# A change to a kernel

A Trainium2 kernel in Tile. Each change is traced through the code before it is run; then its result is given, and at the end why.

## The inputs

From the reference program:

~~~python
D_MODEL = 1024
BATCH = 1
SEQ = 256
DEPTH = 2
N_META = 16
CHUNK = 128
PAD = CHUNK
ROPE_THETA = 10000.0
EPS = 1e-6
LB_FLOOR = 1e-30
RET_HEADS = 4
RET_DK = 128
RET_DV = 256
HG_HEADS = 8
HG_DK = 128
HG_DV = 128
DA_HEADS = 8
DA_DH = 64
DA_DV = 2 * DA_DH
N_BRANCH = 3
BRANCH_WIDTH = 1024
D_FF = 2816
CONV_W = 3
Q_BLOCK = 128
MASK_VALUE = -1e30
RET_QK_W = RET_HEADS * RET_DK
RET_V_W = RET_HEADS * RET_DV
HG_K_W = HG_HEADS * HG_DK
HG_V_W = HG_HEADS * HG_DV
DA_QK_W = DA_HEADS * 2 * DA_DH
DA_V_W = DA_HEADS * DA_DV
IN_SPLITS = (RET_QK_W, RET_QK_W, RET_V_W, RET_V_W, HG_K_W, HG_K_W, HG_V_W, HG_V_W, DA_QK_W, DA_QK_W, DA_V_W, N_BRANCH * D_MODEL)
IN_WIDTH = sum(IN_SPLITS)
F32 = jnp.float32
kernel_name = 'hybrid_retention_hgrn2_diffattn_block'
_drawn_inputs = setup_inputs
def setup_inputs(seed: int = 0) -> dict:
    key = jax.random.key(seed)
    ks = jax.random.split(key, 16)
    def nrm(k, shape, scale):
        return jax.random.normal(k, shape, F32) * scale
    return {
        'x': nrm(ks[0], (BATCH, SEQ, D_MODEL), 1.0),
        'meta': nrm(ks[1], (N_META, D_MODEL), 1.0),
        'norm_mix_g': 1.0 + nrm(ks[2], (DEPTH, D_MODEL), 0.02),
        'w_in': nrm(ks[3], (DEPTH, D_MODEL, IN_WIDTH), D_MODEL ** -0.5),
        'w_branch': nrm(ks[4], (DEPTH, N_BRANCH, BRANCH_WIDTH, D_MODEL), BRANCH_WIDTH ** -0.5),
        'w_out': nrm(ks[5], (DEPTH, D_MODEL, D_MODEL), D_MODEL ** -0.5),
        'hg_lb': nrm(ks[6], (DEPTH, HG_K_W), 0.1),
        'da_lambda': nrm(ks[7], (DEPTH, 4, DA_DH), 0.1),
        'da_subln_g': 1.0 + nrm(ks[8], (DEPTH, DA_DV), 0.02),
        'norm_ffn_g': 1.0 + nrm(ks[9], (DEPTH, D_MODEL), 0.02),
        'w_ffn_in': nrm(ks[10], (DEPTH, D_MODEL, 2 * D_FF), D_MODEL ** -0.5),
        'ffn_conv_w': nrm(ks[11], (DEPTH, CONV_W, 2 * D_FF), CONV_W ** -0.5),
        'ffn_conv_b': nrm(ks[12], (DEPTH, 2 * D_FF), 0.01),
        'w_ffn_out': nrm(ks[13], (DEPTH, D_FF, D_MODEL), D_FF ** -0.5),
        'norm_final_g': 1.0 + nrm(ks[14], (D_MODEL,), 0.02),
    }
def setup_inputs(seed=0):
    import zlib
    import numpy as np
    out = dict(_drawn_inputs(seed))
    spreads = {}
    factors = {'da_subln_g': 4.753,
     'norm_ffn_g': 2.723,
     'ffn_conv_b': 5.683,
     'norm_final_g': 8.311,
     'hg_lb': 8.0}
    for name, (base, spread) in spreads.items():
        noise = np.random.default_rng([zlib.crc32(name.encode()), seed]).standard_normal(out[name].shape)
        drawn = base * np.exp(spread * noise) if base else spread * noise
        out[name] = __import__('jax').numpy.asarray(drawn.astype(out[name].dtype))
    for name, factor in factors.items():
        out[name] = (out[name] * factor).astype(out[name].dtype)
    return out
~~~

## The kernel

This version passes the check below. Parts that the changes do not touch are left out, as marked.

~~~python
import bisect
import heapq
import math
from contextlib import ExitStack
import numpy as np
import concourse.bass as bass
import concourse.tile as tile
from concourse import mybir
from concourse.bass_isa import ReduceOp
F32 = mybir.dt.float32
F32R = mybir.dt.float32r
U8 = mybir.dt.uint8
U16 = mybir.dt.uint16
AF = mybir.ActivationFunctionType
ALU = mybir.AluOpType
PSUM = bass.MemoryType.PSUM
ADD, SUB, MUL = ALU.add, ALU.subtract, ALU.mult
P = 128
DEPTH = 2
META = 16
SEQ = 256
T = META + SEQ
D = 1024
KD = D // P
FF = 2816
FK = FF // P
EPS = 1e-6
THETA = 10000.0
RET_HEADS, RET_DK = 4, 128
DA_DH = 64
MASKED = -1e30
LEVELS = (64, 32, 16, 8, 4, 2, 1)
TAIL = T - 2 * P
BANK = 512
CHUNK_TILES = 8
SLOTS = 14
RAWS, ROUNDED = 7, 5
LEAD = 6.0
MARGIN = 12.0
EARLY = 12.0
DEFER = 4
WARM = 11
MARKS = "+!*"
LATE = 3
ASIDE, LATER = 8, 6.0
AROUND = FK - 2
HOLD, PULL = 3.0, 8.0
SAFE = 1.0
SURE = 0.3
URGENT = 3
BASE = {"rq": 0, "rk": 4, "rv": 8, "rg": 16, "hq": 24, "hf": 32, "hi": 40, "hg": 48,
        "dq": 56, "dk": 64, "dv": 72, "m0": 80, "m1": 88, "m2": 96}
def _pairs(name, lo, hi):
    return [(name, j) for j in range(lo, hi)]
ORDER = (
# ... lines 56 to 74 left out
def _ktiles(name):
    return FK if name == "fo" else KD
def _ks(name):
    ks = list(range(_ktiles(name)))
    if name in BASE or name == "fi":
        return ks
    blocks = [ks[i : i + 4][::-1] for i in range(0, len(ks), 4)]
    if name == "wo":
        blocks[-1] = [5, 4, 7, 6]
    return sum(blocks, [])
# ... lines 85 to 106 left out
STREAM = sum(2 * _ktiles(n) for n, _ in ORDER if n[0] not in MARKS)
T0 = META - 2
FULL = ("rk", "rv", "hf", "hi", "dk", "dv")
def _moving(x, t0=0):
    return x.rearrange("p (two t) -> p t two", two=2)[:, t0 // 2 :, :]
def _stored(x, t0=0):
    if len(x.shape) == 2:
        return x.rearrange("p (two t) -> p two t", two=2)[:, :, t0 // 2 :]
    return x.rearrange("p a (two t) -> p a two t", two=2)[:, :, :, t0 // 2 :]
def _in_order(x):
    if len(x.shape) == 2:
        return x.rearrange("p (t two) -> p two t", two=2)
    return x.rearrange("p a (t two) -> p a two t", two=2)
def _took(columns):
    return max(0.1117, columns / 2400 + 0.0025)
def _rope_perm(d):
    out = []
    for q in range(d // 32):
        out += list(range(16 * q, 16 * q + 16))
        out += list(range(d // 2 + 16 * q, d // 2 + 16 * q + 16))
    return np.array(out)
def _columns(name, tile_):
    c = np.arange(tile_ * P, (tile_ + 1) * P)
    if name in ("rq", "rk"):
        return c[_rope_perm(128)]
    if name in ("dq", "dk"):
        p = _rope_perm(64)
        return c[np.concatenate([p, 64 + p])]
    return c
# ... lines 136 to 158 left out
def _rope_tables(d, reps):
    f = np.float32
    inv = f(THETA) ** (-np.arange(0, d, 2, dtype=f) / f(d))
    ang = np.arange(T, dtype=f)[None, :] * inv[:, None].astype(f)
    cos, sin = np.cos(ang).astype(f), np.sin(ang).astype(f)
    perm = _rope_perm(d)
    c = np.concatenate([cos, cos])[perm]
    s = np.concatenate([-sin, sin])[perm]
    return np.tile(c, (reps, 1)), np.tile(s, (reps, 1))
C_COS_R, C_SIN_R, C_COS_D, C_SIN_D, C_MASK, C_IDENT, C_OWN, C_DECT, C_FIRST, C_SUM, C_MAP, C_END = \
    np.cumsum([0, T, T, T, T, T, P, P, P, 4 * META, 4 * META, 2]).tolist()
def _constants():
# ... lines 171 to 177 left out
    lg = np.log1p(-np.exp2(-5.0 - np.arange(RET_HEADS, dtype=f))).astype(f)
    def decay(keys, queries):
        gap = (queries[None, :] - keys[:, None]).astype(f)
        d = np.exp(lg[None, :, None] * np.maximum(gap, 0)[:, None, :]) * f(RET_DK ** -0.5)
        return np.where(gap[:, None, :] >= 0, d, 0).astype(f)
# ... lines 183 to 188 left out
    hd, m, q = k[:, None] // (2 * META), k[:, None] // META % 2, k[:, None] % META
    to, key = k[None, : 4 * META] // META, k[None, : 4 * META] % META
    c[:, C_FIRST:C_SUM] = np.where((hd == to) & (key <= q), 0.0, MASKED)
    c[:, C_SUM:C_MAP] = (hd == to) & (key == q)
    c[:, C_MAP:] = np.concatenate([m == 0, m == 1], axis=1)
    def level(s, keys, queries):
        q, key = np.arange(queries)[None, :], np.arange(keys)[:, None]
        return ((key // (2 * s) == q // s) & (key % (2 * s) < s)).astype(f)
    def odd(keys, queries):
        return (np.arange(keys)[:, None] == 2 * np.arange(queries)[None, :] + 1).astype(f)
    def even(keys, queries):
        return (np.arange(keys)[:, None] == np.arange(queries)[None, :] // 2 * 2).astype(f)
    lev = np.zeros((P, 2 * 64 + 192), f)
    block = [level(s, 32, 16) for s in LEVELS[2:6]] + [odd(32, 16), even(32, 32)]
    lev[:, :112] = np.tile(np.concatenate(block, axis=1), (4, 1))
# ... lines 204 to 206 left out
S_GM, S_GF, S_LB, S_SUB, S_CW, S_CB, S_END = np.cumsum(
    [0, DEPTH * KD, DEPTH * KD, DEPTH * 8, DEPTH, DEPTH * 3 * 2 * FK, DEPTH * 2 * FK]).tolist()
L_LAM, L_END = 5 * 64, 5 * 64 + DEPTH * 4 * DA_DH
def _small(norm_mix_g, norm_ffn_g, hg_lb, da_subln_g, ffn_conv_w, ffn_conv_b):
    def feat(a):
        a = a.reshape(-1, a.shape[-1] // P, P)
        return a.transpose(2, 0, 1).reshape(P, -1)
    parts = [feat(norm_mix_g), feat(norm_ffn_g), feat(hg_lb), feat(da_subln_g),
             feat(ffn_conv_w), feat(ffn_conv_b)]
    return np.ascontiguousarray(np.concatenate(parts, axis=1))
# ... lines 217 to 231 left out
    def __init__(self, engine, run, cost, key, func):
        self.engine, self.run, self.cost, self.key, self.func = engine, run, cost, key, func
        self.tiles, self.need, self.after, self.then, self.ready, self.fed, self.due = set(), 0, [], [], 0.0, 0.0, math.inf
class _Plan:
    LAG = {"pe": 0.20, "act": 0.13, "dve": 0.12, "pool": 0.15, "sp": 2.0}
    SAME = {"pe": 0.0, "act": 0.13, "dve": 0.12, "pool": 0.1, "sp": 0.0}
    FREE = 0.05
    SHARE = 0.35
    RELOAD = 8.0
    SWITCH = 1.3
    SETS = {AF.Exp: "le", AF.Ln: "le", AF.Silu: "silu", AF.Sigmoid: "sigmoid"}
    def __init__(self, tc):
        self.tc, self.nc = tc, tc.nc
        self.ops, self.seen, self.tag, self.room, self.same = [], {}, {}, {}, {}
        self.key = 0.0
        self.group = None
        self.psum = set()
        self.main = []
    def tile(self, pool, shape, dtype, tag, bufs, name):
        t = pool.tile(shape, dtype, tag=tag, name=name, bufs=bufs)
        n = t.tensor.name
        self.seen[n] = []
        if tag in ("main", "bank", "acc"):
            self.psum.add(n)
        self.tag[n] = tag
        self.room[tag] = bufs
        return t
    def own(self, *aps):
        name = aps[0].tensor.name
        self.seen[name] = []
        for ap in aps:
            self.same[ap.tensor.name] = name
    def _span(self, ap):
        step = ap.ap[0][0]
        lo = ap.offset % step
        hi = lo + 1 + sum((n - 1) * abs(s) for s, n in ap.ap[1:])
        if ap.tensor.name in self.psum:
            lo, hi = lo // BANK * BANK, -(-hi // BANK) * BANK
        if ap.dtype == U16:
            lo, hi = lo / 2, hi / 2
        return self.same.get(ap.tensor.name, ap.tensor.name), lo, hi
# ... lines 273 to 299 left out
    def hold(self, *tiles):
        for t in tiles:
            self.ops[-1].tiles.add(t.tensor.name)
    def queue(self, first, last):
        first.need += 1
        last.then.append(first)
    def in_turn(self, ops):
        taken, last = {}, {}
        for op in ops:
            for n in sorted(op.tiles):
                tag = self.tag[n]
                if n in taken:
                    self.queue(op, taken[n])
                    continue
                taken[n] = op
                if last.get(tag, op) is not op:
                    self.queue(op, last[tag])
                last[tag] = op
    def spread(self, ops, a, b):
        total = sum(o.cost + 0.25 for o in ops)
        at = 0.0
        for o in ops:
            o.key = a + (b - a) * at / total
            at += o.cost + 0.25
# ... lines 324 to 342 left out
        def push(op):
            nonlocal count
            count += 1
            heapq.heappush(later[op.engine], (op.ready, count, op))
# ... lines 347 to 349 left out
        def start(op, t):
            want = {}
            for n in op.tiles:
                if n not in held:
                    want[self.tag[n]] = want.get(self.tag[n], 0) + 1
            op.room = 0.0
            for tag, k in want.items():
                if len(free[tag]) < k:
                    return None
                op.room = max(op.room, sorted(free[tag])[k - 1])
            return max(t, op.room)
        def rank(op, t):
            if op.engine == "pe" and op not in mains:
                if max(op.fed, op.room) + SAFE > t:
                    return math.inf
                return op.key - PULL if beside and op.fed + SURE <= t else op.key + HOLD
            if op.due - reached < URGENT:
                return op.due - 1000.0
            late = 8.0 if op.func in self.SETS and self.SETS[op.func] != tables else 0.0
            return op.key + late
# ... lines 370 to 443 left out
    def issue(self):
        order = [None] + self.order()
        with self.tc.manual_schedule():
            for op in order:
                if op is None:
                    self.nc.scalar.preload_act_table_set("natural_log_exp_and_others")
                else:
                    op.run()
class _Engine:
    def __init__(self, plan, engine, name, fixed, each):
        self.plan, self.engine, self.name, self.fixed, self.each = plan, engine, name, fixed, each
# ... lines 455 to 489 left out
class _Weights:
    def __init__(self, plan, w, act, dve, sp):
# ... lines 492 to 495 left out
        nc.alloc_sbuf_tensor("weights", [P, (RAWS + ROUNDED) * CHUNK_TILES * P], F32)
        base = nc.sbuf_base - (RAWS + ROUNDED) * size
        def place(name, i, dt):
            t = nc.alloc_sbuf_tensor_at(name, [P, CHUNK_TILES * P], dt, offset=base + i * size)
            return t.ap()
# ... lines 501 to 526 left out
    def chunk(self):
        for _ in range(CHUNK_TILES):
            self.next()
        return self.cut
def build(tc, a, depth=DEPTH, probe=None):
    with ExitStack() as ctx:
        plan = _Plan(tc)
        _trace(ctx, tc, plan, a, depth, probe or {})
        plan.issue()
    return plan
def _trace(ctx, tc, plan, a, depth, probe):
# ... lines 538 to 545 left out
    cp = ctx.enter_context(tc.tile_pool(name="cp", bufs=1))
    sp = ctx.enter_context(tc.tile_pool(name="sp", bufs=SLOTS))
    gp = ctx.enter_context(tc.tile_pool(name="gp", bufs=3))
    tp = ctx.enter_context(tc.tile_pool(name="tp", bufs=2))
    mp = ctx.enter_context(tc.tile_pool(name="mp", bufs=2, space=PSUM))
    bp = ctx.enter_context(tc.tile_pool(name="bp", bufs=2, space=PSUM))
    serial = [0]
    def new(pool_, shape, dt, tag, bufs, name):
        serial[0] += 1
        return plan.tile(pool_, shape, dt, tag, bufs, f"{name}_{serial[0]}")
    def fixed(shape, name, dt=F32):
        return new(cp, shape, dt, name, 1, name)
    def slot(name, dt=F32):
        return new(sp, [P, 4 * T], dt, "slot", SLOTS, name)
    def slot4(name, dt=F32):
        return slot(name, dt).rearrange("p (a t) -> p a t", a=4)
    def gate_tile(name):
        return new(gp, [P, KD, T], F32, "gate", 3, name)
    def temp(cols, tag, bufs=2):
        return new(tp, [P, cols], F32, tag, bufs, tag)
    def temp2(tag, bufs=2):
        return temp(2 * T, tag, bufs).rearrange("p (a t) -> p a t", a=2)
    def bank(name):
        return new(bp, [P, 512], F32, "bank", 2, name)
    def acc_bank(name):
        return new(bp, [P, 512], F32, "acc", 2, name)
    def tt(out, x, y, op):
        dve.tensor_tensor(out=out, in0=x, in1=y, op=op)
    def stt(out, x, s, y, op0, op1):
        dve.scalar_tensor_tensor(out=out, in0=x, scalar=s, in1=y, op0=op0, op1=op1)
    def ts(out, x, s1, s2, op0, op1=ALU.bypass):
        dve.tensor_scalar(out=out, in0=x, scalar1=s1, scalar2=s2, op0=op0, op1=op1)
    def pair(t, n=2):
        return t.unsqueeze(1).to_broadcast([t.shape[0], n, t.shape[1]])
    def note(name, t):
        if name in probe:
            sync.dma_start(probe[name], t)
# ... lines 583 to 601 left out
    plan.key = 18.0 + EARLY
    dve.tensor_copy(masks, once[:, :L_LAM])
    plan.key = -5.0
    def ones(value, name):
        t = fixed([P, P], name)
        pool.memset(t, value)
        return t
# ... lines 609 to 619 left out
    def x_tile(k, folded):
        return tuple(t[:, k % 4, :] for t in xs[1 if k >= 4 else 2 if folded else 0])
# ... lines 622 to 624 left out
    def lambda_init(li):
        return 0.8 - 0.6 * math.exp(-0.3 * li)
    def parameters():
# ... lines 628 to 633 left out
        tt(sm, e[:, 0], e[:, 1], ADD)
        dve.reciprocal(sm, sm)
        tt(e, e, pair(sm), MUL)
        tt(lbp[:, 0], e[:, 0], e[:, 0], SUB)
# ... lines 638 to 644 left out
        tt(pr, lp[:, :, 0, :], lp[:, :, 1, :], MUL)
        dve.tensor_reduce(out=sl, in_=pr, axis=mybir.AxisListType.X, op=ADD)
        act.activation(sl, sl, AF.Exp)
        for li in range(DEPTH):
# ... lines 649 to 653 left out
    def rsqrt(out, ms, scale=1.0):
        act.activation(out, ms, AF.Ln, bias=eps, scale=scale)
        act.activation(out, out, AF.Exp, scale=-0.5)
    class Norm:
        def __init__(self, g, first=0, adds=dve):
            self.g, self.first, self.adds = g, first, adds
            self.acc = temp2("sum", 1)[:, :, first:]
            self.rest = None
            self.folded = False
            self.pairs = 0
        def take(self, ks):
            for k in ks:
                hi, lo = (_stored(t) for t in x_tile(k, False))
                x = _in_order(h[:, k, :])
                act.activation(hi, x, AF.Identity, scale=self.g[:, k : k + 1])
                stt(lo, x, self.g[:, k : k + 1], hi.bitcast(F32), MUL, SUB)
        def square(self, ks):
            x = h[:, ks[0] : ks[-1] + 1, self.first :]
            if ks[0] == 0:
                act.activation(self.acc, x, AF.Square)
                return
            sq = temp2("two_c", 1)[:, : len(ks), self.first :]
            act.activation(sq, x, AF.Square)
            if ks[-1] == KD - 1 and len(ks) == 1:
                self.rest = sq[:, 0, :]
            else:
                acc = self.acc[:, : len(ks), :]
                self.adds.tensor_tensor(out=acc, in0=acc, in1=sq, op=ADD)
        def mean(self):
            tt(self.acc[:, 0, :], self.acc[:, 0, :], self.acc[:, 1, :], ADD)
            if self.adds is pool:
                self.ps = bank("ms")[:, self.first : T]
                pe.matmul(self.ps, ones_d, self.acc[:, 0, :], start=True, stop=True)
        def finish(self):
            if self.rest is None:
                self.mean()
            else:
                tt(self.acc[:, 0, :], self.acc[:, 0, :], self.rest, ADD)
            if self.adds is pool:
                rsqrt(rstd[:, self.first :], self.ps)
                return
            total = self.acc[:, 1, :]
            pool.partition_all_reduce(total, self.acc[:, 0, :], P, ReduceOp.add)
            rsqrt(rstd[:, self.first :], total, 1.0 / D)
# ... lines 698 to 713 left out
    def le_set():
        silus = [op for op in plan.ops if op.func == AF.Silu]
        op = plan.add("act", None, 0.0, [], [], AF.Ln)
        for before in silus:
            plan.queue(op, before)
    clock = [0.0]
    ahead = []
    def products(xs, name, j, t0=0):
# ... lines 722 to 725 left out
        tiles = turns.pop(0)
        main = lambda: new(mp, [P, 2, 512], F32, "main", 2, "main")[:, :, t0:T]
        if name == "fi" and j < AROUND and j % 2:
            ps = {j: [bank("fi")[:, t0:T], acc_bank("fi")[:, t0:T]]}
# ... lines 730 to 743 left out
            def run(o=to[i, f], wh=wh, wl=wl, hi=hi, lo=lo, first=not begun, last=left[i, f] == 0):
                nc.tensor.matmul(o, wh, hi, start=first, stop=False)
                nc.tensor.matmul(o, wh, lo, start=False, stop=False)
                nc.tensor.matmul(o, wl, hi, start=False, stop=last)
# ... lines 748 to 754 left out
    def evacuate(out, ps):
        factor = pair(rstd[:, T - ps.shape[2] :])
        if norm.folded:
            act.activation(out, ps, AF.Copy)
        elif norm.adds is pool and norm.pairs == 1:
            act.activation(out, ps, AF.Copy)
            plan.key += 2.0
            pool.tensor_tensor(out=out, in0=out, in1=factor, op=MUL)
        else:
            tt(out, ps, factor, MUL)
    def rotate(out, ps, table):
        t0 = T - ps.shape[2]
        sh = temp2("two_c", 1)[:, :, t0:]
        dve.stream_shuffle(sh, ps, mask=[(i + 16) % 32 for i in range(32)])
        tt(out, ps, pair(const[:, 2 * table * T + t0 : (2 * table + 1) * T]), MUL)
        tt(sh, sh, pair(const[:, (2 * table + 1) * T + t0 : (2 * table + 2) * T]), MUL)
        tt(out, out, sh, ADD)
    def both_tails(t, outer=None):
        dims = [list(t.ap[0]), [P, 2]] + ([outer] if outer else []) + [[1, TAIL]]
        return bass.AP(t.tensor, t.offset + P, dims)
    def split(hi, lo, x):
        act.activation(hi, x, AF.Copy)
        tt(lo, x, hi.bitcast(F32), SUB)
    def weave(hi, lo, x, t0):
        split(_stored(hi, t0), _stored(lo, t0), _in_order(x))
    def planes(name, n):
        return new(tp, [P, 4 * T], U16, "vsrc", 4, name)[:, : 2 * n].rearrange("p (i x) -> p i x", i=2)
    def to_tokens(src, vt, e):
        apart, turned = planes("apart", 4 * P), planes("turned", 4 * P)
        halves = lambda t, i: t.bitcast(U16).rearrange("p a (x two) -> p a x two", two=2)[:, :, :, i]
        top = vt if isinstance(vt, tuple) else None
        for i in range(2):
# ... lines 787 to 802 left out
    def flip(out, x):
        t = planes("turned", 2 * P)
        apart, turned = (t[:, i].rearrange("p (i x) -> p i x", i=2) for i in range(2))
        halves = lambda t, i: t.bitcast(U16).rearrange("p (x two) -> p x two", two=2)[:, :, i]
        for i in range(2):
            act.activation(apart[:, i], halves(x, i), AF.Copy)
        for i in range(2):
            sync.dma_start(turned[:, i].rearrange("p (b x) -> p b x", x=P), apart[:, i], transpose=True)
        for i in range(2):
            act.activation(halves(out, i), turned[:, i], AF.Copy)
    def tail_tokens(tails):
        vs = temp(P, "vs", 4)
        plan.key += 1.0
        flip(vs, tails)
        return vs
    def inverse(r, sq, n):
        pool.partition_all_reduce(r, sq, P, ReduceOp.add)
        rsqrt(r, r, 1.0 / n)
    def apart_values(name):
        cut = [slot(name, F32R) for _ in range(2)]
        rest = slot(name)
        return [(x[:, :BANK], x[:, BANK : 2 * BANK], rest[:, b * BANK : (b + 1) * BANK]) for b, x in enumerate(cut)]
    def two_parts(x):
        hi, lo = (new(tp, [P, T], F32R, tag, 2, tag)[:, : x.shape[1]] for tag in ("kt", "near"))
        weave(hi, lo, x, 0)
        return _moving(hi), _moving(lo)
    def thrice(o, v, ec, hi, lo, alone=False):
        wh, wl = (t[:, ec] for t in v[:2])
        def run():
            nc.tensor.matmul(o, wh, hi, start=True, stop=False)
            nc.tensor.matmul(o, wh, lo, start=False, stop=False)
            nc.tensor.matmul(o, wl, hi, start=False, stop=alone)
        plan.add("pe", run, 3 * _took(o.shape[-1]), [o], [wh, wl, hi, lo])
    def split_blocks(name, blocks, t0):
        his, los = [], []
        for x in blocks:
            hi, lo = slot4(name + "hi", F32R), slot4(name + "lo", F32R)
            weave(hi, lo, x[:, :, t0:], t0)
            his.append(hi)
            los.append(lo)
        return lambda k: (his[k // 4][:, k % 4, :], los[k // 4][:, k % 4, :])
    for li in range(depth):
        last = li == depth - 1
# ... lines 846 to 859 left out
        def ret_tail():
            q, k = (st[n][:, :, 2 * P :].unsqueeze(1).to_broadcast([P, 2, 4, TAIL]) for n in ("rq", "rk"))
            ks = temp(P, "tw")
            twice = lambda t: t.rearrange("p (e h t) -> p e h t", e=2, h=4)
            act.activation(twice(ks), k, AF.Copy)
            s1 = bank("s1")[:, :P]
# ... lines 866 to 873 left out
        def ret_head(hd):
            q, k, vt, gate = st["rq"], st["rk"], st["rvt"], st["rg"]
            if hd == 0:
# ... lines 877 to 879 left out
                weave(*st["rs"], q[:, :, t0:], t0)
                keys = slot("rs", F32R)[:, : 8 * P].rearrange("p (i h t) -> p i h t", i=2, h=4)
                split(keys[:, 0], keys[:, 1], k[:, :, :P])
                st["rs"].append(keys)
            dec = st["dec"][:, hd, :]
            s1 = bank("s1")
            a1 = temp(T + P + TAIL, "wts")
            parts = ((0, t0, t0, dec[:, t0:]), (P, P, T, dec[:, : P + TAIL]))
            hi, lo, keys = st["rs"]
            thrice(s1[:, t0:T], (keys[:, 0, hd], keys[:, 1, hd]), slice(0, P), *(_moving(x[:, hd, :], t0) for x in (hi, lo)), True)
            plan.hold(a1)
            pe.matmul(s1[:, T : 2 * T - P], k[:, hd, P : 2 * P], q[:, hd, P:], start=True, stop=True)
# ... lines 892 to 895 left out
            os = [acc_bank("ro") for _ in range(2)]
            sq = temp2("sum", 1)
            for e in range(2):
                o = os[e]
# ... lines 900 to 918 left out
        def hg_heads():
            hs = range(4)
            tail = slice(2 * P, T)
            halves = lambda t, s, end=2 * P: t[:, :, :end].rearrange("p h (n two s) -> p h n two s", two=2, s=s)
            right = lambda t, s: halves(t, s, t.shape[2])[:, :, :, 1, :]
            tokens = lambda c, t: slice(c * P + 32 * t, c * P + 32 * t + 32)
            def fill(out, mask, x):
                s = out.shape[3]
                mask = mask.rearrange("p (n s) -> p n s", s=s).unsqueeze(1).to_broadcast([P, 8, 16 // s, s])
                dve.copy_predicated(out, mask, x.rearrange("p g (n s) -> p g n s", s=s))
            def blocks(calls, outs, ins):
                def run():
                    for o, keys, x in calls:
                        nc.tensor.matmul(o, keys, x, start=True, stop=True)
                plan.add("pe", run, 0.02 * len(calls) + 0.2, outs, ins)
            class Half:
                def __init__(self, b):
                    self.b = b
                    self.k, self.q, self.total = st[f"hf{b}"], st[f"hq{b}"], st[f"he{b}"]
                def begin(self):
                    col = lambda t, hd: t[:, li, 4 * self.b + hd : 4 * self.b + hd + 1]
                    k, q, total = self.k, self.q, self.total
                    for hd in hs:
                        ts(total[:, hd, :], total[:, hd, :], col(keep, hd), col(floor, hd), MUL, ADD)
                        ts(k[:, hd, :], k[:, hd, :], col(keep, hd), None, MUL)
                    self.at = slot4("at")
                    self.kt = temp(T, "kt")[:, : 4 * 4 * TAIL].rearrange("p (l h t) -> p l h t", l=4, h=4)
                    self.qt = qt = temp(12 * TAIL, "qt")
                    self.qt1, self.qt2 = (qt[:, c : c + 64].rearrange("p (h t) -> p h t", h=4) for c in (0, 64))
                    self.qt4, self.qt8 = (qt[:, c : c + 32].rearrange("p (h t) -> p h t", h=4) for c in (128, 160))
                    self.am = temp(4 * TAIL, "am", 3)
                    self.near = temp(T, "near")[:, : 8 * 32].rearrange("p (g t) -> p g t", g=8)
                    pool.memset(self.at[:, :, :P], 0.0)
                    pool.memset(self.am, 0.0)
                    pool.memset(self.near, 0.0)
                    self.extra = slot("extra")
                    self.odd = odd = self.extra[:, : 8 * P].rearrange("p (h c t) -> p h c t", h=4, c=2)
                    act.activation(self.qt2[:, :, 8:], right(q[:, :, tail], 1)[:, :, :, 0], AF.Copy)
                    act.activation(odd[:, :, :, 64:], q[:, :, : 2 * P].rearrange("p h (c n two) -> p h c n two", c=2, two=2)[:, :, :, :, 1], AF.Copy)
                    tt(right(q, 1), right(q, 1), right(total, 1), MUL)
                    self.room, self.at0 = slot("tot"), 0
                def quarters(self, out, x):
                    return [(out[32 * t : 32 * t + 32, 2 * hd + c], self.k[:, hd, c * P + 32 * t : c * P + 32 * t + 32], x(hd, c, t))
                            for hd in hs for c in range(2) for t in range(4)]
                def calls(self, s, pl):
                    k, q, odd = self.k, self.q, self.odd
                    wide = self.wide = pl[:, 256 * self.b : 256 * self.b + 256].rearrange("p (g t) -> p g t", g=8)
                    some = self.some = pl[:, 128 * self.b : 128 * self.b + 128].rearrange("p (g t) -> p g t", g=8)
                    if s == 1:
                        return self.quarters(wide, lambda hd, c, t: q[:, hd, tokens(c, t)]), [k, q]
                    if s == 2:
                        return self.quarters(wide.rearrange("p g (two t) -> p g two t", two=2),
                                             lambda hd, c, t: odd[:, hd, c, :].rearrange("p (two t) -> p two t", two=2)[:, :, 16 * t : 16 * t + 16]), [k, odd]
                    if s < 32:
                        return self.quarters(some.rearrange("p g (n s) -> p g n s", s=s), lambda hd, c, t: right(q[:, hd : hd + 1, tokens(c, t)], s)[:, 0]), [k, q]
                    if s == 32:
                        far = self.far = some.rearrange("p (h two) t -> p h (two t)", two=2)
                        return [(far[64 * n + 32 * c : 64 * n + 32 * c + 32, hd], k[:, hd, c * P + 64 * n : c * P + 64 * n + 32],
                                 q[:, hd, c * P + 64 * n + 32 : c * P + 64 * n + 64]) for hd in hs for n in range(2) for c in range(2)], [k, q]
                    far = self.far = pl[:, : 4 * 80].rearrange("p (h t) -> p h t", h=4)
                    calls = []
                    for hd in hs:
                        keys = lambda t: k[:, hd, t : t + 32]
                        lanes = [slice(t, t + 32) for t in range(0, P, 32)]
                        calls += [(far[lanes[t], hd, :64], keys(t // 2 * P + t % 2 * 32), q[:, hd, t // 2 * P + 64 : t // 2 * P + P]) for t in range(4)]
                        calls += [(far[lanes[t], hd, 64:], keys(P + 32 * t), self.last_q[:, hd, :] if t < 2 else q[:, hd, tail]) for t in range(4)]
                    return calls, [k, q, self.last_q]
                def ahead(self, s):
                    q = self.q
                    if s == 2:
                        act.activation(self.odd[:, :, :, :64].rearrange("p h c (n s) -> p h c n s", s=2),
                                       q[:, :, : 2 * P].rearrange("p h (c n two s) -> p h c n two s", c=2, two=2, s=2)[:, :, :, :, 1, :], AF.Copy)
                    elif s == 4:
                        self.at2 = self.extra[:, 4 * TAIL : 4 * (P + 2 * TAIL)].rearrange("p (h t) -> p h t", h=4)
                        pool.memset(self.at2, 0.0)
                    elif s == 32:
                        for t in range(4):
                            here = slice(32 * t, 32 * t + 32)
                            for c, to in enumerate((self.at, self.at2)):
                                act.activation(to[here, :, here], self.near[here].rearrange("p (h c) t -> p h c t", c=2)[:, :, c, :], AF.Copy)
                    elif s == 64:
                        self.last_q = self.extra[:, : 4 * TAIL].rearrange("p (h t) -> p h t", h=4)
                        tt(self.last_q, q[:, :, tail], self.total[:, :, 3:4].to_broadcast([P, 4, TAIL]), MUL)
                def behind(self, i, s):
                    k, q, at, near, wide, total = self.k, self.q, self.at, self.near, self.wide, self.total
                    if s == 1:
                        dve.copy_predicated(near, lev[:, 80:112].unsqueeze(1).to_broadcast([P, 8, 32]), wide)
                    elif s == 2:
                        fill(right(near, 2), lev[:, 48:64], wide[:, :, :16])
                        fill(right(near, 1), lev[:, 64:80], wide[:, :, 16:])
                    elif s < 32:
                        fill(right(near, s), lev[:, 16 * (i - 2) : 16 * (i - 1)], self.some)
                    elif s == 32:
                        for n in range(2):
                            for c in range(2):
                                x = self.far[64 * n + 32 * c : 64 * n + 32 * c + 32]
                                to = (at, self.at2)[c][64 * n : 64 * n + 32, :, 64 * n + 32 : 64 * n + 64]
                                if c:
                                    act.activation(to, x, AF.Copy)
                                else:
                                    dve.tensor_copy(to, x)
                    else:
                        far = self.far
                        dve.tensor_copy(at[:64, :, 64:P], far[:64, :, :64])
                        act.activation(self.at2[:64, :, 64:P], far[64:, :, :64], AF.Copy)
                        act.activation(self.at2[:, :, P:], far[:, :, 64:], AF.Copy)
                    if s <= 8:
                        act.activation(self.kt[:, 6 - i, :, :], k[:, :, tail], AF.Copy)
                        if s == 1:
                            act.activation(self.qt1, q[:, :, tail], AF.Copy)
                        else:
                            to = {2: self.qt2[:, :, :8], 4: self.qt4, 8: self.qt8}[s]
                            act.activation(to.rearrange("p h (n s) -> p h n s", s=s), right(q[:, :, tail], s), AF.Copy)
                    end = 2 * P if s > 8 else T
                    n = end // (2 * s)
                    both = total[:, :, : 2 * n].rearrange("p h (n two) -> p h n two", two=2)
                    first = both[:, :, :, 0:1]
                    if s == 1:
                        qr = q.rearrange("p h (n two) -> p h n two", two=2)
                        tt(qr, qr, first.to_broadcast([P, 4, n, 2]), MUL)
                    else:
                        qr = halves(q, s, end)[:, :, :, 1, :]
                        tt(qr, qr, first.to_broadcast([P, 4, n, s]), MUL)
                    kl = halves(k, s, end)[:, :, :, 0, :]
                    tt(kl, kl, both[:, :, :, 1:2].to_broadcast([P, 4, n, s]), MUL)
                    self.total = self.room[:, self.at0 : self.at0 + 4 * n].rearrange("p (h n) -> p h n", h=4)
                    self.at0 += 4 * n
                    tt(self.total.unsqueeze(3), first, both[:, :, :, 1:2], MUL)
                def end(self):
                    k, q, kt, qt = self.k, self.q, self.kt, self.qt
                    pm = acc_bank("pm")
                    for i, cols in enumerate((slice(0, 128), slice(128, 192))):
                        pe.matmul(pm[:, cols], kt[:, 2 * i : 2 * i + 2].rearrange("p l h t -> p (l h t)"), qt[:, cols], start=True, stop=True)
                    amh = self.am[:64].rearrange("p (h t) -> p h t", h=4)
                    dve.copy_predicated(self.am[:64], inner[:, :64], pm[:64, :64])
                    low = pm[64:, 64:128].rearrange("p (h t) -> p h t", h=4)
                    for s, c, x in ((2, 64, low[:, :, :8]), (1, 96, low[:, :, 8:]), (4, 128, pm[:64, 128:160]), (8, 160, pm[64:, 160:192])):
                        if s > 2:
                            x = x.rearrange("p (h t) -> p h t", h=4)
                        split_q = lambda t: t.rearrange("p h (n s) -> p h n s", s=s)
                        lm = inner[:, c : c + 32].rearrange("p (h t) -> p h t", h=4)
                        dve.copy_predicated(right(amh, s), split_q(lm), split_q(x))
                    tt(q[:, :, tail], q[:, :, tail], self.total[:, :, 1:2].to_broadcast([P, 4, TAIL]), MUL)
                    for g in range(2):
                        px = bank("px")[:, : 2 * (P + TAIL)].rearrange("p (h t) -> p h t", h=2)
                        for j in range(2):
                            pe.matmul(px[:, j, :], k[:, 2 * g + j, :P], q[:, 2 * g + j, P:], start=True, stop=True)
                        act.activation(self.at[:, 2 * g : 2 * g + 2, P:], px, AF.Copy)
            two = [Half(b) for b in range(2)]
            for x in two:
                x.begin()
            for i, s in reversed(list(enumerate(LEVELS))):
                for x in two:
                    x.ahead(s)
                banks = [bank("lev") for _ in range(2 if s == 64 else 1)]
                calls, ins = [], []
                for x, pl in zip(two, banks * (3 - len(banks))):
                    mine, read = x.calls(s, pl)
                    calls += mine
                    ins += read
                blocks(calls, banks, ins)
                for x in two:
                    x.behind(i, s)
            for x in two:
                x.end()
            return [lambda x=x: hg_outputs(x.b, x.am, x.at, x.at2) for x in two]
        def hg_outputs(b, am, at, at2):
            vt = st[f"hvt{b}"]
            pt = bank("ht")[:, : 4 * TAIL]
            pe.matmul(pt, st[f"hvs{b}"], am, start=True, stop=True)
            inside = temp(4 * TAIL, "am", 3)
            act.activation(inside, pt, AF.Copy)
            for hd in range(4):
                g = st["hg"][:, 4 * b + hd, t0:]
                o = acc_bank("ho")
                ec = slice(hd * P, hd * P + P)
                thrice(o[:, t0:T], vt, ec, *two_parts(at[:, hd, t0:]))
                pe.matmul(o[:, P:T], vt[2][:, ec], at2[:, hd, :], start=False, stop=True)
                tt(o[:, 2 * P : T], o[:, 2 * P : T], inside[:, hd * TAIL : (hd + 1) * TAIL], ADD)
                sq = temp(T, "hsq", 3)
                act.activation(sq[:, t0:], o[:, t0:T], AF.Square)
                tt(g, o[:, t0:T], g, MUL)
                r = temp(T, "hr", 3)
                inverse(r[:, t0:], sq[:, t0:], P)
                tt(g, g, r[:, t0:], MUL)
        def da_first(b):
            q, k = st[f"dq{b}"], st[f"dk{b}"]
            scale = DA_DH ** -0.5
            x = temp(T + P + TAIL, "wts")
            qs, p, w = x[:, :P], x[:, P : P + 4 * META], x[:, 2 * P : 3 * P]
            nm, sm, cf = (x[:, 3 * P + i : 3 * P + i + 1] for i in range(3))
            pool.memset(qs, 0.0)
            for m in range(2):
                half = slice(64 * m, 64 * m + 64)
                act.activation(qs.rearrange("p (h m q) -> p h m q", h=4, m=2)[half, :, m, :], q[half, :, :META], AF.Copy)
            pool.memset(w, 0.0)
            turned = x[:, T : T + P]
            s = bank("ds")
            pe.matmul(s[:, : 4 * META].rearrange("p (h k) -> p h k", h=4), qs, k[:, :, :META], start=True, stop=True)
            dve.tensor_tensor_reduce(out=p, in0=s[:, : 4 * META], in1=const[:, C_FIRST:C_SUM], scale=1.0,
                                     scalar=-3e38, op0=ADD, op1=ALU.max, accum_out=nm)
            ts(nm, nm, -scale, None, MUL)
            act.activation(p, p, AF.Exp, bias=nm, scale=scale, accum_out=sm)
            dve.reciprocal(cf, sm)
            tt(cf, cf, fmap[:, li : li + 1], MUL)
            dve.tensor_reduce(out=w[:, :META], in_=p.rearrange("p (h k) -> p k h", h=4), axis=mybir.AxisListType.X, op=ADD)
            ts(w[:, :META], w[:, :META], cf, None, MUL)
            flip(turned, w)
# ... lines 1127 to 1130 left out
        def da_scores(b, heads):
            q, k = st[f"dq{b}"], st[f"dk{b}"]
            banks = [[bank("ds") for _ in range(2)], [acc_bank("ds") for _ in range(2)]]
            sb = [[temp(2 * T, tag) for tag in ("two_a", "two_b")] for _ in heads]
            tiles = ((META + P, T, 0), (META, META + P, T))
            def scores():
                for hd, ss in zip(heads, banks):
                    for q0, nk, at in tiles:
                        for m in range(2):
                            half = slice(64 * m, 64 * m + 64)
                            nc.tensor.matmul(ss[m][:, at : at + nk], q[half, hd, q0 : q0 + P], k[half, hd, :nk], start=True, stop=True)
            plan.add("pe", scores, 1.75, [x[:, : T + P + META] for ss in banks for x in ss],
                     [x[:, hd, :] for x in (q, k) for hd in heads])
            plan.hold(*sum(sb, []))
            return [(ss, p, temp(12, "dm")) for ss, p in zip(banks, sb)]
        def da_pair(b, heads):
            scale = DA_DH ** -0.5
# ... lines 1148 to 1151 left out
            for (ss, sb, _), (nm, _, _) in zip(lanes, parts):
                for i, m, cols in pairs:
                    mask = const[:, C_MASK + T - (cols.stop - cols.start) : C_MASK + T]
                    dve.tensor_tensor_reduce(out=sb[m][:, cols], in0=ss[m][:, cols], in1=mask, scale=1.0,
                                             scalar=-3e38, op0=ADD, op1=ALU.max, accum_out=nm[:, i, m : m + 1])
                ts(nm, nm, -scale, None, MUL)
            for hd, (_, sb, _), (nm, sm, cf) in zip(heads, lanes, parts):
                da_rest(b, hd, sb, nm, sm, cf, tiles)
        def da_rest(b, hd, sb, nm, sm, cf, tiles):
            vt, out = st[f"dvt{b}"], st[f"da{b}"]
            scale = DA_DH ** -0.5
            for i, (q0, nk, at) in enumerate(tiles):
                for m in range(2):
                    p = sb[m][:, at : at + nk]
                    act.activation(p, p, AF.Exp, bias=nm[:, i, m : m + 1], scale=scale, accum_out=sm[:, i, m : m + 1])
            dve.reciprocal(cf, sm)
            tt(cf[:, :, 1], cf[:, :, 1], nlam[:, li : li + 1].to_broadcast([P, 2]), MUL)
            for i, (q0, nk, at) in enumerate(tiles):
# ... lines 1170 to 1175 left out
            apart, turned = planes("apart", 3 * P), planes("turned", 3 * P)
            halves = lambda t, i: t.bitcast(U16).rearrange("p (x two) -> p x two", two=2)[:, :, i]
            for i in range(2):
                for c, n, at in ((0, 2 * P, P), (T, P, 0)):
# ... lines 1180 to 1192 left out
        def sub_norm(out, o):
            n = o.shape[1]
            sq = temp(T, "hsq", 3)[:, :n]
            act.activation(sq, o, AF.Square)
            act.activation(out, o, AF.Copy, scale=subg[:, li : li + 1])
            r = temp(T, "hr", 3)[:, :n]
            inverse(r, sq, P)
            tt(out, out, r, MUL)
        def da_tail(b):
# ... lines 1202 to 1204 left out
            w = temp(P, "tw")
            blocks = lambda t: t.rearrange("p (h t) -> p h t", t=TAIL)
            tt(blocks(w), pair(turned[:, P - TAIL : P], 8), blocks(const[:, C_OWN : C_OWN + P]), MUL)
            x = acc_bank("do")[:, :P]
# ... lines 1209 to 1214 left out
        def behind(f, until, apart=1, after=1):
            plan.group = ops = []
            rest = f()
            plan.group = None
            plan.in_turn(ops)
            mine = chains.setdefault(until[:2], [])
            mine.append((ops, after))
            if len(mine) > apart:
                before, which = mine[-1 - apart]
                plan.queue(ops[0], before[-which])
            jobs.append((until, clock[0], ops))
            return rest
        def settle(name):
            mine = [x for x in jobs if x[0] == name]
            jobs[:] = [x for x in jobs if x[0] != name]
            n = len(mine)
            for i, (_, begin, ops) in enumerate(mine):
                begin = max(begin, mine[0][1])
                span = clock[0] - MARGIN - begin
                step = span / (n + 1)
                plan.spread(ops, begin + i * step, begin + (i + 2) * step if n > 1 else begin + span)
        def block(name):
            if name not in st:
                st[name] = slot4(name)
            return st[name]
        def values(ps, vt, e):
            src = temp2("vsrc", 4)
            evacuate(src, ps)
            plan.key += 2.0
            to_tokens(src, vt, e)
            return src
        def residual():
# ... lines 1247 to 1250 left out
            for g, (t, c) in enumerate(((0, 0), (0, 1), (1, 0))):
                apart, turned = planes("apart", 4 * P), planes("turned", 4 * P)
                halves = lambda x, i: x.bitcast(U16).rearrange("p k (x two) -> p k x two", two=2)[:, :, :, i]
                for i in range(2):
                    act.activation(apart[:, i].rearrange("p (k x) -> p k x", k=4), halves(h[:, 4 * c : 4 * c + 4, META + t * P : META + (t + 1) * P], i), AF.Copy)
# ... lines 1256 to 1260 left out
        def final():
# ... lines 1262 to 1269 left out
            sq, old = st["sq"], st["old"]
            tokens = slice(META + P, T)
            plan.key = clock[0] - 1.0
            for k in range(4):
                pe.matmul(accs[1][1][:, k * P : (k + 1) * P], h[:, 4 + k, tokens], ident, is_transpose=True, start=k == 0, stop=False)
            cost = 3 * _took(BANK)
            groups = [(t, c) for t in range(2) for c in range(2)]
# ... lines 1277 to 1289 left out
                def run(o=o, wh=wh, wl=wl, gh=gh, gl=gl, first=k == 0 and not turned, end=k == FK - 1):
                    nc.tensor.matmul(o, gh, wh, start=first, stop=False)
                    nc.tensor.matmul(o, gl, wh, start=False, stop=False)
                    nc.tensor.matmul(o, gh, wl, start=False, stop=end)
# ... lines 1294 to 1314 left out
        for name, j in ORDER:
            if name == "+ret":
                behind(ret_tail, "ret", 2)
                for hd in range(RET_HEADS):
                    behind(lambda: ret_head(hd), "ret", 2)
            elif name == "+hg":
                st["hgo"] = behind(hg_heads, "hg")
            elif name in ("+hgoa", "+hgob"):
                behind(st["hgo"]["ab".index(name[4])], "hgo" + name[4])
            elif name in ("+daa", "+dab"):
                b = "ab".index(name[3])
                st[f"da{b}"] = slot4("da")
                behind(lambda: da_first(b), "da", 2)
                for g in range(2):
                    behind(lambda: da_pair(b, (2 * g, 2 * g + 1)), "da", 2, 8)
                behind(lambda: da_tail(b), "da", 2)
            elif name[0] == "!":
                settle(name[1:])
# ... lines 1333 to 1345 left out
            if name in BASE:
                lo = 0 if name in FULL else t0
                ps = products(lambda k: x_tile(k, norm.folded), name, j, lo)
                if name in ("rg", "hg", "m0", "m1", "m2"):
                    if j == 0:
# ... lines 1351 to 1418 left out
            elif name == "wo":
                hi, lo = st["yhi"], st["ylo"]
                ps = products(lambda k: (hi[k // 4][:, k % 4, :], lo[k // 4][:, k % 4, :]), name, j, t0)
                tt(h[:, both, t0:], h[:, both, t0:], ps, ADD)
                if j == 0:
# ... lines 1424 to 1428 left out
            elif name == "fi":
                ps = products(lambda k: x_tile(k, norm.folded), name, j, t0)
                first = META if last else 0
                if j % 4 == 0:
# ... lines 1433 to 1442 left out
                if not norm.folded:
                    us = temp2("two_a")[:, :, t0:]
                    if isinstance(ps, list):
                        for f in range(2):
# ... lines 1447 to 1485 left out
def kernel(**inputs):
# ... lines 1487 to 1491 left out
    for name, v in arrays.items():
        feed[f"in_{name}"] = v
        args[name] = nc.dram_tensor(f"in_{name}", v.shape, mybir.dt.from_np(v.dtype), kind="ExternalInput").ap()
    args["out"] = nc.dram_tensor("out", (P, 2 * D), F32, kind="ExternalOutput").ap()
# ... lines 1496 to 1501 left out
~~~

## The check

Each version is built for the chip and then run in the instruction-level simulator with its race detector on. The run must end, and the outputs must be finite and agree with the reference within bounds. A version can fail by a data race, a semaphore race, a deadlock, NaN or inf, wrong values, a read of memory that it has not written, or a refusal by the build. The simulator fills memory that was never written with NaN and refuses most reads of bytes that still belong to an earlier tile. Tile gives a tile its slot at its first write; tiles of one tag take their slots in the order in which the code first writes them, while other ready work may be reordered; a deadlock over slots is found when the kernel is built. The race detector takes semaphore waits and drains, with what follows from them, as order. Queue order serves between TensorE's matmuls and transposes, except in the row-tile case below; on another engine it does not order a compute instruction's write after an earlier compute instruction's read, whatever the distance. It also counts as data races, when nothing orders them, two engines on one PSUM bank and 32-partition quadrant, reads included; two matmuls from different row tiles of one tiling mode into one bank and quadrant; and two Pool instructions in which different Q7 cores both read or both write the same 16 partitions, the cores being counted from each operand's start partition. A wait on an engine's compute instruction covers its earlier compute instructions. Most reads of SBUF or PSUM bytes last written under another tensor's name are refused, padding included.

## Change 1, to the kernel above

~~~diff
--- before.py
+++ after.py
@@ -957,20 +957,22 @@
                     act.activation(odd[:, :, :, 64:], q[:, :, : 2 * P].rearrange("p h (c n two) -> p h c n two", c=2, two=2)[:, :, :, :, 1], AF.Copy)
                     tt(right(q, 1), right(q, 1), right(total, 1), MUL)
                     self.room, self.at0 = slot("tot"), 0
-                def quarters(self, out, x):
-                    return [(out[32 * t : 32 * t + 32, 2 * hd + c], self.k[:, hd, c * P + 32 * t : c * P + 32 * t + 32], x(hd, c, t))
+                def quarters(self, out, x, n=32):
+                    return [(out[32 * t : 32 * t + n, 2 * hd + c], self.k[:, hd, c * P + 32 * t : c * P + 32 * t + n], x(hd, c, t))
                             for hd in hs for c in range(2) for t in range(4)]
                 def calls(self, s, pl):
                     k, q, odd = self.k, self.q, self.odd
                     wide = self.wide = pl[:, 256 * self.b : 256 * self.b + 256].rearrange("p (g t) -> p g t", g=8)
                     some = self.some = pl[:, 128 * self.b : 128 * self.b + 128].rearrange("p (g t) -> p g t", g=8)
                     if s == 1:
-                        return self.quarters(wide, lambda hd, c, t: q[:, hd, tokens(c, t)]), [k, q]
+                        keys = k[:, :, : 2 * P].rearrange("p h (n two) -> p h n two", two=2)[:, :, :, 0]
+                        return [(wide[32 * t : 32 * t + 16, 2 * hd + c], keys[:, hd, 64 * c + 16 * t : 64 * c + 16 * t + 16], q[:, hd, tokens(c, t)])
+                                for hd in hs for c in range(2) for t in range(4)], [k, q]
                     if s == 2:
                         return self.quarters(wide.rearrange("p g (two t) -> p g two t", two=2),
                                              lambda hd, c, t: odd[:, hd, c, :].rearrange("p (two t) -> p two t", two=2)[:, :, 16 * t : 16 * t + 16]), [k, odd]
                     if s < 32:
-                        return self.quarters(some.rearrange("p g (n s) -> p g n s", s=s), lambda hd, c, t: right(q[:, hd : hd + 1, tokens(c, t)], s)[:, 0]), [k, q]
+                        return self.quarters(some.rearrange("p g (n s) -> p g n s", s=s), lambda hd, c, t: right(q[:, hd : hd + 1, tokens(c, t)], s)[:, 0], 32 - s), [k, q]
                     if s == 32:
                         far = self.far = some.rearrange("p (h two) t -> p h (two t)", two=2)
                         return [(far[64 * n + 32 * c : 64 * n + 32 * c + 32, hd], k[:, hd, c * P + 64 * n : c * P + 64 * n + 32],
@@ -1071,12 +1073,19 @@
                 for x in two:
                     x.ahead(s)
                 banks = [bank("lev") for _ in range(2 if s == 64 else 1)]
+                if s in (1, 4, 8, 16):
+                    dve.memset(banks[0][:, : 512 if s == 1 else 256], 0.0)
                 calls, ins = [], []
                 for x, pl in zip(two, banks * (3 - len(banks))):
                     mine, read = x.calls(s, pl)
                     calls += mine
                     ins += read
                 blocks(calls, banks, ins)
+                if s == 1:
+                    placed = temp2("sum", 1).rearrange("p a t -> p (a t)")[:, :512]
+                    dve.stream_shuffle(placed, banks[0], mask=[t // 2 for t in range(32)])
+                    for x in two:
+                        x.wide = placed[:, 256 * x.b : 256 * x.b + 256].rearrange("p (g t) -> p g t", g=8)
                 for x in two:
                     x.behind(i, s)
             for x in two:
~~~

### Trace

1. Hunks in order.
- `quarters` gains `n=32`: the output partitions become `32t : 32t+n` and the key columns of `self.k` become n wide.
- `s == 1`: new call list; stationary operand `keys` (even tokens, step 2, 16 columns), output `wide[32t : 32t+16, 2*hd+c]` in the "lev" bank (tag "bank").
- `s < 32` (4, 8, 16): `quarters(..., 32 - s)`.
- New `dve.memset` of `banks[0]`, 512 columns for s=1, 256 for s=4, 8, 16.
- For s=1: new SBUF tile `placed` (tag "sum", bufs 1), `dve.stream_shuffle` from the bank, `x.wide` rebound to `placed`.

2. Loop order. `reversed(list(enumerate(LEVELS)))` gives (i,s) = (6,1), (5,2), (4,4), (3,8), (2,16), (1,32), (0,64). For s<64 there is one bank and `banks * 2` hands it to both halves. `wide` takes columns `256b : 256b+256`, 512 in all; `some` takes `128b : 128b+128`, 256 in all. The memset widths equal these ranges.

3. Level s=1, indices. `keys[:, hd, n]` is token 2n, n in 0..127. The slice `64c+16t : +16` gives tokens `128c+32t + 0,2,...,30`. First call (hd 0, c 0, t 0): tokens 0..30 even, output partitions 0..15. Middle (c 1, t 1): n 80..95, tokens 160..190, queries `tokens(1,1)` = 160..191, partitions 32..47. Last (c 1, t 3): n 112..127, tokens 224..254, partitions 96..111. Shapes: stationary [128,16], moving [128,32], output [16,32]. Output starts are 0, 32, 64, 96, the tile positions that the Trainium skill's page "TensorE: Matmul & The Clock Gate" allows. All calls contract over 128 rows, so one row tile writes the bank.

4. Does the shuffle put each score where the mask reads it? In a quadrant, row j now holds key 2j. The existing `rotate` mask `(i+16)%32` is its own inverse, so it does not settle the direction. Read as "output i takes input mask[i]", `t // 2` gives row 2j and row 2j+1 the score of key 2j. The other reading would send two inputs to one output and leave rows 16..31 without a source, so it does not describe a usable mask. The consumer is `dve.copy_predicated(near, lev[:, 80:112]..., wide)`. Columns of `lev`: four `level` blocks 0..64, `odd` 64..80, `even(32, 32)` 80..112. `even` selects key == query // 2 * 2, even rows only. Row 2j of `placed` equals the old row 2j, so `near` receives the same values; the duplicated odd rows are masked out.

5. The rebinding. `calls` sets `self.wide` to the PSUM view, the new lines overwrite `x.wide` afterwards, and `behind` reads `self.wide` after that. At s=2 `calls` resets it to the new bank. `placed` is [P, 544] cut to 512; all 128 partitions × 512 columns are written by the shuffle before the read. `copy_predicated` now has all operands in SBUF, all starting at partition 0, so the two-quadrant hazard does not arise.

6. Levels 4, 8, 16: are dropped keys ever selected? `level(s, 32, 16)` requires `key % (2*s) < s`. For s=4 keys 28..31 give 4..7, not below 4; s=8 keys 24..31 give 8..15; s=16 keys 16..31 give 16..31. None is selected. `fill` uses `lev[:, 16*(i-2) : 16*(i-1)]`: i=4 columns 32..48 (s=4), i=3 16..32 (s=8), i=2 0..16 (s=16), matching `LEVELS[2:6]` = 16, 8, 4, 2. Outputs are [28,16], [24,16], [16,16] per call. The selected scores are unchanged.

7. Unwritten rows. `fill` reads `self.some` on all 128 partitions and the shuffle's operand is the whole bank. Rows 32t+n..32t+31 are no longer written by a matmul. The memset writes them under the same "lev" tile first: 512 columns for s=1, 256 for the others, which covers every column read. s=2 keeps n=32 and s=32, 64 are untouched. No read of unwritten or older bytes remains.

8. Does the memset mix with accumulation? Each call is `start=True, stop=True`. The Trainium skill's page "PSUM — Partial Sum Buffer" states that a first matmul clears bits and not data, overwrites its own elements, and leaves inactive partitions of a written quadrant untouched. The zeros stay in the dropped rows, earlier groups keep their data, and nothing accumulates later. The fp32 VectorE write is a 4-byte dtype, which that page requires; the stationary stride does not make the PSUM pattern non-contiguous.

9. Order on the bank. Memset (VectorE write), matmuls (TensorE write), shuffle or `fill` (VectorE read). `blocks` declares `banks` as outputs, `_span` widens PSUM spans to the whole bank, and the code order is memset, matmuls, read. The same page warns that two engines on one bank and quadrant collide; these three touch one tile and Tile's bank tracking places semaphore waits between different engines. At s=1 `copy_predicated` no longer reads PSUM, the shuffle is the only reader. The memset follows earlier VectorE readers of the slot's previous tile; the slot is only granted after that tile's release, which depends on all its accessors. The shuffle's write and the following VectorE read of `placed` form a tracked read-after-write on one tile. How `add` and `__getattr__` record operands and costs for `dve.memset` is left out.

10. Slots: can the tags deadlock? The memset becomes the first write of the "lev" tile, so the "bank" slot (bufs 2) is taken by a VectorE op. `in_turn` chains first takers per tag inside the group; it now records the memset as taker and queues the matmul op behind it. The bank is then held until the matmul's inputs are ready: k and q from the previous `behind`, which need only the previous bank. At s=1 the shuffle holds a bank and wants the single "sum" slot. Other "sum" users: `Norm.acc` and `sq` in `ret_head`. `Norm.mean` with `adds is pool` holds "sum" and wants one "bank". One slot is free for it unless both are held. Could the s=2 bank be held too? It has no memset; its taker is the matmul op, whose k and q inputs come from `behind(6,1)` and which `in_turn` queues after the s=1 taker; k and q scaling does not depend on the shuffle, so s=2 could take the second bank while the shuffle waits. A cycle needs a "sum" holder that still wants a "bank" at that moment. The Norm feeding this layer ends before `hf`/`hq` are evacuated with `rstd`, unless folded; `ret_head` takes its bank `s1` before `sq` and afterwards uses "acc". The placement of `+ret` and `+hg` in ORDER, `order` and the rest of `ret_head` are left out.

11. First-write order within a tag. `issue` runs the ops in the plan's order under `manual_schedule`, and `start` refuses an op until its tag has room, so the writes follow an order already slot-checked. No new tag and no larger tile: space is unchanged.

12. Weighing. Values match at all four levels, unwritten rows are covered, and no certain fault was found. The possible faults are a slot cycle over "sum" and "bank", then a refusal of the strided 16-column stationary operand or a reversed shuffle. The riskiest new access is the whole-bank read by the shuffle, closed by `dve.memset(banks[0][:, : 512 if s == 1 else 256], 0.0)`. The version is expected to pass.

Verdict before the run: it passes the check (chance of passing: 72 in 100).

### Result

The version passed the check.

## Why change 1 passed

A near version read memory that it had not written, or went out of bounds:

~~~text
RuntimeError: Attempt to read data for psum tensor lev_64_155 (id: 11) accessed memory that's potentially conflicting with
  - warm_8_99 (line 251, 
~~~

From that version to this one:

~~~diff
--- before.py
+++ after.py
@@ -1074,4 +1074,6 @@
                     x.ahead(s)
                 banks = [bank("lev") for _ in range(2 if s == 64 else 1)]
+                if s in (1, 4, 8, 16):
+                    dve.memset(banks[0][:, : 512 if s == 1 else 256], 0.0)
                 calls, ins = [], []
                 for x, pl in zip(two, banks * (3 - len(banks))):
~~~

The change narrows the matmul outputs. `wide[32 * t : 32 * t + 16, 2 * hd + c]` writes 16 of each 32 partitions at s=1, and `32 - s` writes 28, 24 and 16 at s=4, 8, 16. The readers still span all 128 partitions: `dve.stream_shuffle(placed, banks[0], ...)` and `fill(..., self.some)`.

The deciding rule is the check's, and the message reports such a conflict: most reads of bytes that still belong to another tile are refused, whether or not a mask discards them afterwards. `dve.memset(banks[0][:, : 512 if s == 1 else 256], 0.0)` writes those rows under the "lev" tile first, with widths equal to the ranges of `wide` and `some`.

Without that line the near version read `lev_64_155` where bytes still belonged to `warm_8_99`. The reader is likely the s=1 shuffle, the first level run; the message does not name it. Before the change, 32-row outputs covered every row read.

The values hold because `level` needs `key % (2 * s) < s`, which excludes the dropped keys, and `even` selects rows 2j, filled from row j by `t // 2`. The Trainium skill's page "PSUM — Partial Sum Buffer" states that a first matmul clears bits, not data, so the zeros stay. A chip run: not run.

The trace in hindsight. Step 7 decided it: the memset covers the rows the matmuls no longer write. Steps 4 and 6 closed the values.

Step 10 is loose, not false, in "k and q from the previous `behind`, which need only the previous bank": the scalings of `qr` and `kl` read `total`, not a bank, but the scaling of `kl` overwrites `k`, which that level's matmuls read, so it waits for them and so for their bank. The step is wrong in giving the s=2 matmul op "k and q inputs": `calls` returns `[k, odd]` there, and `odd` holds copies of `q`.

Step 4 guessed the shuffle's direction by elimination. Steps 9 to 11 rested on left-out `add`, `__getattr__`, `order`, ORDER and `ret_head`. The pass settles, for build and simulator, the doubts listed in step 12: no slot cycle over "sum" and "bank", no refusal of the strided stationary operand, and a shuffle direction that gives values within bounds.

To carry over. When a change narrows the partitions that matmuls write into a PSUM tile, list every reader's full partition and column range, masked copies and shuffles included, and check that some instruction writes those bytes under the same tile before the read.
